# A change to a kernel

A Trainium2 kernel in raw Bass. Each change is traced through the code before it is run; then its result is given, and at the end why.

## The inputs

From the reference program:

~~~python
D_MODEL = 1024
BATCH = 1
SEQ = 256
DEPTH = 2
MOBA_HEADS = 8
HEAD_DIM = D_MODEL // MOBA_HEADS
ROT_DIM = HEAD_DIM // 4
ROPE_THETA = 500000.0
MOBA_BLOCK = 256
MOBA_TOPK = 3
MOBA_Q_CHUNK = 32
DSA_HEADS = 8
DSA_KV_HEADS = 2
DSA_TOPK_MAX = 256
DSA_Q_CHUNK = 128
IDX_HEADS = 8
IDX_DIM = 64
IDX_ROT_DIM = IDX_DIM // 4
D_FF = -(-8 * D_MODEL // (3 * 256)) * 256
MOBA_W = MOBA_HEADS * HEAD_DIM
DSA_QW = DSA_HEADS * HEAD_DIM
DSA_KVW = DSA_KV_HEADS * HEAD_DIM
IDX_QW = IDX_HEADS * IDX_DIM
IN_SIZES = (MOBA_W, MOBA_W, MOBA_W, DSA_QW, DSA_KVW, DSA_KVW, IDX_QW, IDX_DIM, IDX_HEADS, D_MODEL, D_MODEL)
N_IN = 3 * MOBA_W + DSA_QW + 2 * DSA_KVW + IDX_QW + IDX_DIM + IDX_HEADS + 2 * D_MODEL
N_MOD = 6
NORM_EPS = 1e-6
NEG_INF = -1e30
kernel_name = "hybrid_moba_dsa_gated_block"
_drawn_inputs = setup_inputs
def setup_inputs(seed: int = 0) -> dict:
    key = jax.random.key(seed)
    ks = jax.random.split(key, 16)
    f32 = jnp.float32
    x = jax.random.normal(ks[0], (BATCH, SEQ, D_MODEL), f32)
    c = jax.random.normal(ks[1], (BATCH, D_MODEL), f32)
    offset = jax.random.randint(ks[2], (BATCH, 1), 0, 4096, dtype=jnp.int32)
    positions = (offset + jnp.arange(SEQ, dtype=jnp.int32)[None, :]).astype(jnp.int32)
    def nrm(k, shape, fan_in):
        return jax.random.normal(k, shape, f32) * (fan_in ** -0.5)
    def gain(k):
        return 1.0 + 0.05 * jax.random.normal(k, (DEPTH, D_MODEL), f32)
    return {
        "x": x,
        "c": c,
        "positions": positions,
        "w_ada": nrm(ks[3], (DEPTH, D_MODEL, N_MOD * D_MODEL), D_MODEL),
        "b_ada": 0.01 * jax.random.normal(ks[4], (DEPTH, N_MOD * D_MODEL), f32),
        "g_pre_mix": gain(ks[5]),
        "g_post_mix": gain(ks[6]),
        "w_in": nrm(ks[7], (DEPTH, D_MODEL, N_IN), D_MODEL),
        "w_out": nrm(ks[8], (DEPTH, D_MODEL, D_MODEL), D_MODEL),
        "g_pre_ffn": gain(ks[9]),
        "g_post_ffn": gain(ks[10]),
        "w_gate": nrm(ks[11], (DEPTH, D_MODEL, D_FF), D_MODEL),
        "w_up": nrm(ks[12], (DEPTH, D_MODEL, D_FF), D_MODEL),
        "w_down": nrm(ks[13], (DEPTH, D_FF, D_MODEL), D_FF),
    }
def setup_inputs(seed=0):
    import zlib
    import numpy as np
    out = dict(_drawn_inputs(seed))
    spreads = {}
    factors = {}
    for name, (base, spread) in spreads.items():
        noise = np.random.default_rng([zlib.crc32(name.encode()), seed]).standard_normal(out[name].shape)
        drawn = base * np.exp(spread * noise) if base else spread * noise
        out[name] = __import__('jax').numpy.asarray(drawn.astype(out[name].dtype))
    for name, factor in factors.items():
        out[name] = (out[name] * factor).astype(out[name].dtype)
    return out
~~~

## The kernel

This version passes the check below. Parts that the changes do not touch are left out, as marked.

~~~python
from contextlib import ExitStack
import numpy as np
import concourse.bass as bass
from concourse import mybir
P = 128
D = 1024
SEQ = 256
DEPTH = 2
TT = SEQ // P
KT = D // P
DH = 128
HALF = DH // 4 // 2
IH, IDH = 8, 64
IHALF = IDH // 4 // 2
# ... lines 15 to 17 left out
EPS = 1e-6
# ... lines 19 to 23 left out
SMALL = IDH + IH
HALF_QI = IH * IDH // 2
FIRST_COLS = (SMALL + HALF_QI, HALF_QI)
N_CHUNK = 15
# ... lines 28 to 31 left out
OUT_UNIT = 1 + 2 * (N_CHUNK - 1)
FFN_UNIT = OUT_UNIT + KT // 2
UNITS = FFN_UNIT + 3 * N_FF
RAW, RING = 3, 5
PIECE = 1024
# ... lines 37 to 44 stand in the diff
I32 = mybir.dt.int32
ALU = mybir.AluOpType
ACT = mybir.ActivationFunctionType
SH1, SC1, GT1, SH2, SC2, GT2 = range(6)
def up_unit(j):
    return FFN_UNIT + (3 * j - 1 if j else 0)
# ... lines 51 to 59 stand in the diff
    rest, parts = 2 * np.pi, []
    for low in (9, 21, 33, 45):
        part = np.floor(rest * 2.0 ** low) / 2.0 ** low
# ... lines 63 to 65 left out
RSQRT_BITS = float(0x5F3759DF - 2 ** 22 - 2 ** 31)
NEWTON = 3
ROUND = 1.5 * 2.0 ** 23
PI_IN = 3.1415925
SPLITS = {2: [u + RING for u in (0, 1, 2)], 3: [u + RING for u in (3, 4)]} \
# ... lines 71 to 80 left out
        return (2, 3, 3, 2, 3, 2, 3, 2, 2, 2, 0), (4, 8)
    return (1, 1, 1, 1, 1, 1, 1, 1, 0, 0, 0), (9,)
# ... lines 83 to 89 stand in the diff
    (l, mid, of, t) for mid in (True, False) for t in range(TT) for of in ("yx" if mid or l + 1 < DEPTH else "y"))]
OWN_NORMS = [n for n, (l, _, of, t) in enumerate(NORMS) if of == "x"]
POOL_NORMS = [n for n in range(len(NORMS)) if n not in OWN_NORMS]
def last_norm(n):
# ... lines 94 to 100 stand in the diff
        def sem(name):
            return ctx.enter_context(nc.semaphore(name))
        ps = ctx.enter_context(nc.psum_tensor("ps", [P, 8, 512], F32))
        QKT, SCO, PTB, OUT = 4, 5, 6, 7
        sb("to_whole_kilobytes", [P, 224])
        raw = sb("raw", [P, RAW, UNIT])
        w_hi = sb("w_hi", [P, RING, UNIT], F32R)
# ... lines 108 to 110 left out
        t_hi = sb("t_hi", [P, KT, SEQ], F32R)
        t_lo = sb("t_lo", [P, KT, SEQ], F32R)
# ... lines 113 to 120 left out
        junk = hbuf[:, 2, :]
        kiw = sb("kiw", [P, TT, SMALL])
        kid = sb("kid", [P, TT, 2, IDH])
        kiT = sb("kiT", [P, SEQ])
        region = sb("region", [P, 4 * SEQ])
        c_rows = region[:, :]
        qiT = region[:, :].rearrange("p (b n) -> p b n", b=4)
        sx = region[:, 0:3 * P]
# ... lines 129 to 135 stand in the diff
        ffn_s = relu[:, :, 0:256]
        score = sb("score", [P, 3 * P])
        keep = sb("keep", [P, 3 * P])
        ffn_m = sb("ffn_m", [P, TT, 256])
        rope_a, rope_b = ffn_m[:, 0, :], ffn_m[:, 1, :]
        const = sb("const", [P, N_CONST])
        ident = const[:, 0:P]
        causal = const[:, P:4 * P]
        inv_freq = const[:, 4 * P:4 * P + HALF]
        ones = sb("ones", [P, P])
        pos = sb("pos", [P, TT], I32)
        cT = sb("cT", [P, KT])
        cs = sb("cs", [P, KT])
        cols = sb("cols", [P, 3, KT])
        first_scale = sb("first_scale", [P, KT])
        first_shift = sb("first_shift", [P, 2, KT])
        posf = sb("posf", [P, TT])
        ang = sb("ang", [P, 7, TT, HALF])
# ... lines 154 to 160 left out
        ssq = sb("ssq", [P, TT])
        rstd = sb("rstd", [P, TT])
        rms = sb("rms", [P, TT, 2])
# ... lines 164 to 167 left out
        s_const = sem("const_landed")
        s_x = sem("x_landed")
# ... lines 170 to 173 left out
        s_first = [sem(f"first_block_landed{i}") for i in range(FIRST_RING)]
# ... lines 175 to 179 left out
        s_ang = sem("angles")
# ... lines 181 to 183 left out
        s_own_rstd = sem("own_rstd_ready")
        s_cs = sem("silu_c")
        s_sin = sem("sines")
        s_hi = sem("hi_split")
        s_pj = sem("pj_copied")
# ... lines 189 to 194 left out
        s_sq = sem("squares_summed")
# ... lines 196 to 206 left out
        s_adause = sem("ada_used")
# ... lines 208 to 214 stand in the diff
        s_qT = sem("qk_turned")
        s_logit = sem("index_logits")
        s_sco = sem("scores")
        s_prT = sem("prob_turned")
        s_av = sem("head_out")
# ... lines 220 to 230 stand in the diff
        N_MM, N_ROPE, N_QT, N_TURN, N_SPLIT = 2 * N_CHUNK, N_CHUNK, N_CHUNK - 2, 12 + 2 * N_FF, 12 + 2 * N_FF
        first_at = (mixed[:, :, :].rearrange("p t n -> p (t n)"),
# ... lines 233 to 240 stand in the diff
            return {"h1": -4, "mix": 0, "h2": 4, "m": 8}[kind] + i + 1
        def is_head(c):
            return FIRST_HEAD <= c < N_CHUNK
# ... lines 244 to 254 left out
        def inverse_rms(engine, link, t, done):
            u, y, e = rms[:, t, 0:1], rstd[:, t:t + 1], rms[:, t, 1:2]
            link(engine.tensor_scalar(u, ssq[:, t:t + 1], EPS, 0.5, ALU.add, ALU.mult))
            link(engine.tensor_scalar(y.bitcast(I32), u.bitcast(I32), -0.5, RSQRT_BITS, ALU.mult, ALU.add))
            for step in range(NEWTON):
                link(engine.tensor_scalar(e, y, u, y, ALU.mult, ALU.mult))
                ins = engine.tensor_scalar(y, e, 1.5, y, ALU.subtract, ALU.mult)
                if step < NEWTON - 1:
                    link(ins)
            ins.then_inc(done, 1)
        def wait_rstd(eng, n):
            if n in OWN_NORMS:
                eng.wait_ge(s_own_rstd, OWN_NORMS.index(n) + 1)
            else:
                eng.wait_ge(s_rstd, POOL_NORMS.index(n) + 1)
        def wait_multiplied(eng, U):
            l, u = U // UNITS, U % UNITS
            if u in used_units[l]:
                eng.wait_ge(s_used, l * N_USED + used_units[l].index(u) + 1)
            elif u < OUT_UNIT:
                c = [chunk_units(l, c)[-1] for c in range(N_CHUNK)].index(u)
                eng.wait_ge(s_mm, l * N_MM + mm_no(c, 1))
# ... lines 277 to 283 left out
        block = ctx.enter_context(nc.Block())
        @block.sync
        def _(sp):
            pieces = [0]
            def load_unit(l, u):
# ... lines 289 to 291 left out
                if U >= RAW:
                    sp.wait_ge(s_lo, U - RAW + 1)
                n = unit_cols(U // UNITS, U % UNITS)
                sp.dma_start(raw[:, U % RAW, 0:n], w_stream[U // UNITS, U % UNITS, :, 0:n]).then_inc(s_raw[U % RAW], 16)
            def load_pieces(count):
                for _ in range(count):
                    n = pieces[0]
                    l, part = MADE[n // KT]
                    dst, landed, _ = piece_at(n)
                    if n >= ADA_RING:
                        sp.wait_ge(s_adause, n - ADA_RING + 1)
                    k = n % KT
# ... lines 304 to 312 stand in the diff
                    load_unit(0, i)
                    continue
                if i >= FIRST_RING:
                    sp.wait_ge(s_mod, i - FIRST_RING + 1)
                    sp.wait_ge(s_first_sh, i - FIRST_RING + 1)
                sp.dma_start(first_at[i % FIRST_RING], ada_first[i, :, :]).then_inc(s_first[i % FIRST_RING], 16)
# ... lines 319 to 341 left out
            for t in range(TT):
                for i in range(2):
                    sp.wait_ge(s_final, 2 * t + i + 1)
                    sp.dma_start(out[t, :, 512 * i:512 * i + 512],
                                 x[:, t, 512 * i:512 * i + 512]).then_inc(s_out, 16)
            sp.wait_ge(s_out, 2 * 16 * TT)
        @block.gpsimd
        def _(pool):
            links = [0]
            def link(ins):
                ins.then_inc(s_pool, 1)
                links[0] += 1
                pool.wait_ge(s_pool, links[0])
            zeroed = [0]
            def seed(buf, l, part, landed):
# ... lines 357 to 359 left out
                pool.dma_start(buf[0:1, :], b_ada[l:l + 1, part * D:(part + 1) * D]).then_inc(landed, 16)
            def reduce(n, i):
                pool.wait_ge(s_adause, KT * (n + 1))
                nc.gpsimd.partition_all_reduce(acc[:, :], tables[i][:, :], P, bass.bass_isa.ReduceOp.add).then_inc(s_reduced, 1)
# ... lines 364 to 413 left out
            pool.wait_ge(s_mod, KT)
            pool.wait_ge(s_first_sh, KT)
# ... lines 416 to 447 left out
        def _(act):
            def split_hi(l, u):
                U = l * UNITS + u
                if U >= DEPTH * UNITS:
                    return
                n = unit_cols(U // UNITS, U % UNITS)
                act.wait_ge(s_raw[U % RAW], 16 * (U // RAW + 1))
                if U >= RING:
                    wait_multiplied(act, U - RING)
# ... lines 457 to 463 stand in the diff
                    nc.scalar.activation(kiw[:, t, :], src[:, 0:SMALL], ACT.Copy)
                    nc.scalar.activation(pj[:, 1, t, 0:HALF_QI], src[:, SMALL:FIRST_COLS[0]], ACT.Copy).then_inc(s_pj, 1)
                    return
                dst = pj[:, c % 3, t, :]
                if c == 1:
                    nc.scalar.activation(dst[:, HALF_QI:2 * HALF_QI], src[:, 0:HALF_QI], ACT.Copy).then_inc(s_pj, 1)
                    return
                if c == 4:
                    act.wait_ge(s_iT, l * 3 + 3)
                elif c == 5:
                    act.wait_ge(s_qT, l * N_QT + 1)
                elif c > 5:
                    act.wait_ge(s_gated, l * HEADS + last_head(c - 3) + 1)
                if c == 2:
                    nc.scalar.activation(dst[:, 0:256], src[:, 0:256], ACT.Copy)
                    nc.scalar.activation(vb[:, t, :], src[:, 256:512], ACT.Copy).then_inc(s_pj, 1)
                elif not is_pair(c):
                    nc.scalar.activation(dst[:, 0:384], src[:, 0:384], ACT.Copy)
                    nc.scalar.activation(dst[:, 384:512], src[:, 384:512], ACT.Tanh, scale=0.5).then_inc(s_pj, 1)
                else:
                    d = dst.rearrange("p (h a n) -> p h a n", h=2, a=2)
                    q = src.rearrange("p (h a n) -> p h a n", h=2, a=2)
                    nc.scalar.activation(d[:, :, 0, :], q[:, :, 0, :], ACT.Copy)
                    nc.scalar.activation(d[:, :, 1, :], q[:, :, 1, :], ACT.Tanh, scale=0.5).then_inc(s_pj, 1)
# ... lines 488 to 498 left out
            def copy_probT(l, v):
# ... lines 500 to 504 left out
                nc.scalar.activation(probT, ps[:, PTB, 0:3 * P], ACT.Copy).then_inc(s_pT, 1)
            def copy_qkT(l, c):
                act.wait_ge(s_qT, l * N_QT + c - 1)
                if c == 2:
                    nc.scalar.activation(kbT[:, :], ps[:, QKT, :], ACT.Copy).then_inc(s_qkT, 1)
# ... lines 510 to 512 left out
                nc.scalar.activation(qkT[:, :], ps[:, QKT, :], ACT.Copy).then_inc(s_qkT, 1)
            def copy_index(l):
                act.wait_ge(s_iT, l * 3 + 1)
                nc.scalar.activation(kiT[:, :], ps[:, OUT, 0:SEQ], ACT.Copy).then_inc(s_iqk, 1)
                for i, bank in enumerate((QKT, PTB)):
                    act.wait_ge(s_iT, l * 3 + 2 + i)
                    nc.scalar.activation(region[:, 512 * i:512 * i + 512], ps[:, bank, :], ACT.Copy).then_inc(s_iqk, 1)
# ... lines 520 to 526 left out
            def act_hi(l, kind, i, dst, src):
                act.wait_ge(s_turn, l * N_TURN + turn_no(kind, i))
                nc.scalar.activation(dst, src, ACT.Copy).then_inc(s_act_hi, 1)
# ... lines 530 to 540 left out
            def sum_squares(n):
                l, mid, of, t = NORMS[n]
                count = 4 * l + (0 if mid else 2) + t + 1
                if of == "y":
                    act.wait_ge(s_y, count)
                elif l < 0:
                    act.wait_ge(s_x, 16)
                else:
                    act.wait_ge(s_xup, count)
                if n > 1:
                    wait_rstd(act, last_norm(n))
                if n:
                    act.wait_ge(s_sq, n)
                src = x[:, t, :] if of == "x" else ps[:, 2 * t:2 * t + 2, :].rearrange("p b n -> p (b n)")
                dst = junk if l >= 0 else ps[:, 0:2, :].rearrange("p b n -> p (b n)")
                nc.scalar.activation(dst, src, ACT.Square, scale=float(D) ** -0.5,
                                     accum_out=ssq[:, t:t + 1]).then_inc(s_sq, 1)
            def border(l, mid):
                to, kind = (l, "h2") if mid else (l + 1, "h1")
                own = [n for n, norm in enumerate(NORMS) if norm[:2] == (l, mid)]
                for n in own:
                    if l >= 0 and NORMS[n][2:] == ("x", 1):
                        h_hi(to, kind, 0)
                    sum_squares(n)
# ... lines 565 to 586 stand in the diff
                        split_hi(l, u)
                copy_chunk(l, 1, 0)
# ... lines 589 to 602 stand in the diff
                    if s in (3, 4):
# ... lines 604 to 606 left out
                    elif s - 1 < N_CHUNK:
# ... lines 608 to 610 left out
                    if s < N_CHUNK:
                        split_hi(l, SPLITS[s][-1])
                    if s >= N_CHUNK - 1:
                        mix_hi(l, s - N_CHUNK + 1)
                    if is_pair(s - 2):
                        softmax_exp(l, vhead(s - 2, 1))
                    if s >= N_CHUNK:
# ... lines 618 to 624 stand in the diff
                    ahead, behind = up_splits(j)
                    for u in ahead[:1]:
                        split_hi(l, u)
                    if j == 1:
                        m_hi_split(l, 0, 1)
                    for t in range(TT):
# ... lines 631 to 637 left out
                        nc.scalar.activation(ffn_s[:, t, :], ps[:, QKT + t, 0:256], ACT.Silu).then_inc(s_silu, 1)
# ... lines 639 to 645 left out
        def _(dve):
            links = [0]
            def link(ins):
                ins.then_inc(s_dve, 1)
                links[0] += 1
                dve.wait_ge(s_dve, links[0])
            def split_lo(l, u):
                U = l * UNITS + u
                if U >= DEPTH * UNITS:
                    return
                n = unit_cols(U // UNITS, U % UNITS)
                dve.wait_ge(s_hi, U + 1)
                nc.vector.tensor_tensor(w_lo[:, U % RING, 0:n], raw[:, U % RAW, 0:n],
                                        w_hi[:, U % RING, 0:n].bitcast(F32), ALU.subtract).then_inc(s_lo, 1)
            pieces = [0]
            def add_pieces(many):
                for _ in range(many):
# ... lines 663 to 667 left out
                    src, landed, count = piece_at(m)
                    dve.wait_ge(landed, count)
                    if m:
                        dve.wait_ge(s_adause, m)
# ... lines 672 to 677 stand in the diff
                if k:
                    dve.wait_ge(s_first_sh, k)
# ... lines 680 to 693 stand in the diff
                                        ALU.subtract).then_inc(s_first_lo, 1)
            def make_table(n):
                table, extra = ((gate_t, 0.0), (scale_t, 1.0))[(n - 1) % 2]
                dve.wait_ge(s_gain, 16 * n)
                nc.vector.scalar_tensor_tensor(out=table[:, :], in0=acc[:, :], scalar=extra, in1=table[:, :],
                                               op0=ALU.add, op1=ALU.mult).then_inc(s_table, 1)
            def rotate(src, dst, heads, width, cos, sin, done):
# ... lines 701 to 703 left out
                for t in range(TT):
# ... lines 705 to 707 left out
                    ins = nc.vector.tensor_tensor(b[:, t], src[:, t], sn, ALU.mult)
                link(ins)
                for t in range(TT):
# ... lines 711 to 715 left out
                    ins = nc.vector.tensor_tensor(x2, a1[:, :, half:], b1[:, :, 0:half], ALU.add)
                ins.then_inc(s_roped, 1)
                dve.wait_ge(s_roped, done)
            def rope(l, c):
                done = l * N_ROPE + c + 1
                if c == 0 and l == 0:
                    dve.wait_ge(s_rope_t, 1)
                dve.wait_ge(s_pj, l * N_MM + (3 if c == 0 else 2 * c + 2))
                if c == 0:
# ... lines 725 to 727 left out
                    src = kiw[:, :, 0:2 * IHALF].rearrange("p t (h w) -> p t h w", h=1)
# ... lines 729 to 752 left out
            def gate_head(l, c, b):
# ... lines 754 to 761 left out
                cols = slice(h * DH, (h + 1) * DH)
                for t in range(TT):
                    dst = gtmp[:, t, :] if merge else mixed[:, t, cols]
                    ins = nc.vector.scalar_tensor_tensor(out=dst, in0=ps[:, OUT, t * P:(t + 1) * P],
                                                         scalar=rinv[:, t:t + 1], in1=gates[:, t, :],
                                                         op0=ALU.mult, op1=ALU.mult)
                if merge:
                    link(ins)
                    ins = nc.vector.tensor_tensor(mixed[:, :, cols], mixed[:, :, cols], gtmp, ALU.add)
                ins.then_inc(s_gated, 1)
                dve.wait_ge(s_gated, l * HEADS + v + 1)
            def add_index(l, i):
                dve.wait_ge(s_relu, 4 * l + i + 1)
                for b in range(2):
                    for t, cols in enumerate((slice(0, P), slice(P, 3 * P))):
                        first = i == 0 and b == 0
                        ins = nc.vector.scalar_tensor_tensor(
# ... lines 779 to 811 left out
            def normed(l, mid, t):
                n = NORMS.index((l, mid, "x", t))
                if n in OWN_NORMS:
                    dve.wait_ge(s_sq, n + 1)
                    inverse_rms(nc.vector, link, t, s_own_rstd)
                wait_rstd(dve, n)
                dve.wait_ge(s_dve, made[t])
                for i in range(2):
                    cols = slice(512 * i, 512 * i + 512)
                    shift = shift_t[:, cols]
                    nc.vector.scalar_tensor_tensor(out=hbuf[:, t, cols], in0=hbuf[:, t, cols],
                                                   scalar=rstd[:, t:t + 1], in1=shift,
                                                   op0=ALU.mult, op1=ALU.add).then_inc(s_h, 1)
            def gated(l, mid, t):
                dve.wait_ge(s_sq, NORMS.index((l, mid, "y", t)) + 1)
                nc.vector.tensor_tensor(hbuf[:, t, :], ps[:, 2 * t:2 * t + 2, :].rearrange("p b n -> p (b n)"),
                                        gate_t[:, :], ALU.mult).then_inc(s_dve, 1)
                links[0] += 1
                made[t] = links[0]
            def added(l, mid, t):
                wait_rstd(dve, NORMS.index((l, mid, "y", t)))
                dve.wait_ge(s_dve, made[t])
                if not mid and l + 1 == DEPTH:
                    for i in range(2):
                        cols = slice(512 * i, 512 * i + 512)
                        nc.vector.scalar_tensor_tensor(out=x[:, t, cols], in0=hbuf[:, t, cols], scalar=rstd[:, t:t + 1],
                                                       in1=x[:, t, cols], op0=ALU.mult, op1=ALU.add).then_inc(s_final, 1)
                    return
                nc.vector.scalar_tensor_tensor(out=x[:, t, :], in0=hbuf[:, t, :], scalar=rstd[:, t:t + 1],
                                               in1=x[:, t, :], op0=ALU.mult, op1=ALU.add).then_inc(s_xup, 1)
                dve.wait_ge(s_xup, 4 * l + (0 if mid else 2) + t + 1)
            made = [0, 0]
            def border(l, mid):
                to, kind = (l, "h2") if mid else (l + 1, "h1")
                more = to < DEPTH
                gated(l, mid, 0)
                added(l, mid, 0)
                if more:
                    dve.wait_ge(s_table, 4 * l + (2 if mid else 4))
                    scaled(0)
                    dve.wait_ge(s_shift, 2 * l + (1 if mid else 2))
                    normed(l, mid, 0)
                gated(l, mid, 1)
                if more:
                    h_lo(to, kind, 0)
                added(l, mid, 1)
                if more:
                    scaled(1)
                    normed(l, mid, 1)
# ... lines 861 to 887 stand in the diff
                        split_lo(l, u)
                    add_pieces(sum(MIX_PIECES[1]))
                for s in range(2, N_CHUNK + 1):
# ... lines 891 to 894 left out
                    if s - 1 < N_CHUNK:
                        rope(l, s - 1)
                    if s in (3, 4):
# ... lines 898 to 904 stand in the diff
                    if s in TOP_STEPS:
# ... lines 906 to 935 left out
                for j in range(N_FF):
# ... lines 937 to 943 left out
                    for t in range(TT):
# ... lines 945 to 950 left out
                        nc.vector.tensor_tensor(ffn_m[:, t, :], ffn_s[:, t, :], ps[:, QKT + t, 256:512],
                                                ALU.mult).then_inc(s_m, 1)
# ... lines 953 to 963 left out
        def _(pe):
            def product(dst, hi, lo, w_h, w_l, first, last):
                nc.tensor.matmul(dst, hi, w_h, start=first, stop=False)
                nc.tensor.matmul(dst, hi, w_l, start=False, stop=False)
                return nc.tensor.matmul(dst, lo, w_h, start=False, stop=last)
            def project(l, c, t, between=None):
                units = chunk_units(l, c)
                cols = FIRST_COLS[c] if c < 2 else 512
                bank = (c % 2) + 2 * t
                if c < 2:
                    pe.wait_ge(s_xup, 4 * l - 1 + t)
                elif c == 2:
                    pe.wait_ge(s_pj, l * N_MM + 1 + 2 * t)
                else:
                    pe.wait_ge(s_pj, l * N_MM + mm_no(c - 2, t))
                per = KT // len(units)
                for k in range(KT):
                    if c == 0 and k % 4 == 0:
                        pe.wait_ge(s_act_lo, l * N_SPLIT + turn_no("h1", 2 * t + k // 4))
                    U = l * UNITS + units[k // per]
                    if t == 0 and k % per == 0:
                        pe.wait_ge(s_lo, U + 1)
                    a = (k % per) * cols
                    ins = product(ps[:, bank, 0:cols], t_hi[:, k, t * P:(t + 1) * P], t_lo[:, k, t * P:(t + 1) * P],
                                  w_hi[:, U % RING, a:a + cols], w_lo[:, U % RING, a:a + cols], k == 0, k == KT - 1)
                    if t == 1 and k == per - 1 < KT - 1:
                        ins.then_inc(s_used, 1)
                    if between and k == KT // 2 - 1:
                        between()
                ins.then_inc(s_mm, 1)
# ... lines 994 to 1008 left out
            def turn(dst, blocks, signal):
                for i, blk in enumerate(blocks):
                    ins = nc.tensor.transpose(dst[:, i * P:(i + 1) * P], blk, ident)
                ins.then_inc(signal, 1)
            def turn_h(l, kind, t):
                for i in range(2):
                    pe.wait_ge(s_h, 8 * l - (4 if kind == "h1" else 0) + 2 * t + i + 1)
                    if t:
                        pe.wait_ge(s_act_lo, l * N_SPLIT + turn_no(kind, i))
# ... lines 1018 to 1025 stand in the diff
                                          for j in range(2) for t in range(TT)], s_iT)
            def turn_qk(l, c):
                pe.wait_ge(s_roped, l * N_ROPE + c + 1)
                if c == 2:
                    pe.wait_ge(s_iqk, 3 * l + 2)
                else:
                    pe.wait_ge(s_qkT, l * N_QT + c - 2)
                step = 2 if is_pair(c) else 1
                turn(ps[:, QKT, :], [pj[:, c % 3, t, step * j * P:(step * j + 1) * P]
                                     for j in range(2) for t in range(TT)], s_qT)
            def index_logits(l, i):
# ... lines 1037 to 1044 stand in the diff
                        ins = nc.tensor.matmul(ps[:, bank, t * P:(2 * t + 1) * P],
                                               qiT[rows, i, t * P:(t + 1) * P], kiT[rows, 0:(t + 1) * P],
                                               start=True, stop=True)
                ins.then_inc(s_logit, 1)
            def scores(l, c, b):
# ... lines 1050 to 1061 left out
                nc.tensor.matmul(ps[:, SCO, P:3 * P], q[:, P:SEQ], k, start=True, stop=True).then_inc(s_sco, 1)
# ... lines 1063 to 1081 left out
                nc.tensor.matmul(ps[:, OUT, P:2 * P], probT[:, 2 * P:3 * P], val[:, 1, :],
                                 start=False, stop=True).then_inc(s_av, 1)
# ... lines 1084 to 1103 stand in the diff
                if k == 0:
                    pe.wait_ge(s_xn, TT)
# ... lines 1106 to 1153 stand in the diff
                    pe.wait_ge(s_qkT, l * N_QT + N_QT - 1 + i)
                if i:
                    pe.wait_ge(s_act_lo, l * N_SPLIT + turn_no("mix", i - 1))
                turn(ps[:, QKT, :],
                     [mixed[:, t, (2 * i + k) * P:(2 * i + k + 1) * P] for k in range(2) for t in range(TT)], s_turn)
            def out_unit(l, i, t, between=None):
                pe.wait_ge(s_act_lo, l * N_SPLIT + turn_no("mix", i))
                if i == 0:
                    pe.wait_ge(s_pj, l * N_MM + mm_no(N_CHUNK - 1, t))
# ... lines 1163 to 1190 left out
            for l in range(DEPTH):
                if l:
                    fill(SCO, t_hi[:, 0, 0:P], t_hi[:, 0:2, :], 2 * SEQ, FFN_FILL)
                    turn_h(l, "h1", 0)
                    fill(SCO, m_hi[:, 0, 0, 0:P], m_hi[:, 0, :, :], 2 * SEQ, TURN_FILL)
                    project(l, 0, 0)
# ... lines 1197 to 1212 stand in the diff
                    if s == 2:
                        turn_index(l)
                    elif s - 1 < N_CHUNK:
                        turn_qk(l, s - 1)
# ... lines 1217 to 1260 left out
                        down_chunk(l, j - 1, 1)
# ... lines 1262 to 1268 stand in the diff
    w_in, w_out, w_gate, w_up, w_down = map(f, (w_in, w_out, w_gate, w_up, w_down))
    sizes = (D, D, D, D, KV_HEADS * DH, KV_HEADS * DH, IH * IDH, IDH, IH, D, D)
    qa, ka, va, qb, kb, vb, qi, ki, wi, ga, gb, end = np.concatenate([[0], np.cumsum(sizes)])
    head = lambda base, h: list(range(base + h * DH, base + (h + 1) * DH))
    chunks = [list(range(ki, wi + IH)) + list(range(qi, qi + HALF_QI)), list(range(qi + HALF_QI, qi + 2 * HALF_QI)),
              list(range(kb, kb + 512))]
    chunks += [head(qb, h) + head(gb, h) + head(qb, h + 1) + head(gb, h + 1) if dsa
# ... lines 1276 to 1296 left out
    ada_first = np.concatenate([
        part(w_ada, SC1).reshape(KT, P, KT, P).transpose(2, 1, 0, 3).reshape(KT, P, D),
        part(w_ada, SH1).reshape(D, KT, P).transpose(1, 2, 0)], axis=2)
    const = np.zeros((P, N_CONST), np.float32)
    const[:, 0:P] = np.eye(P)
    past = np.arange(P)[None, :] <= np.arange(P)[:, None]
    const[:, P:2 * P] = np.where(past, 0.0, NEG)
    const[:, 3 * P:4 * P] = np.where(past, 0.0, NEG)
    const[:, 4 * P:] = (THETA ** (-np.arange(HALF) / HALF)).astype(np.float32)
    return {
        "x_in": f(x).reshape(TT, P, D).transpose(1, 0, 2),
# ... lines 1308 to 1313 stand in the diff
        "b_ada": f(b_ada),
        "gains": np.stack([f(g_pre_mix), f(g_post_mix), f(g_pre_ffn), f(g_post_ffn)]),
        "w_stream": stream,
# ... lines 1317 to 1327 left out
~~~

## The check

Each version is built for the chip and then run in the instruction-level simulator with its race detector on. The run must end, and the outputs must be finite and agree with the reference within bounds. A version can fail by a data race, a semaphore race, a deadlock, NaN or inf, wrong values, a read of memory that it has not written, or a refusal by the build. The simulator fills memory that was never written with NaN and refuses most reads of bytes that still belong to an earlier tile. The race detector takes semaphore waits and drains, with what follows from them, as order. Queue order serves between TensorE's matmuls and transposes, except in the row-tile case below; on another engine it does not order a compute instruction's write after an earlier compute instruction's read, whatever the distance. It also counts as data races, when nothing orders them, two engines on one PSUM bank and 32-partition quadrant, reads included; two matmuls from different row tiles of one tiling mode into one bank and quadrant; and two Pool instructions in which different Q7 cores both read or both write the same 16 partitions, the cores being counted from each operand's start partition. A wait on an engine's compute instruction covers its earlier compute instructions. Most reads of SBUF or PSUM bytes last written under another tensor's name are refused, padding included.

## Change 1, to the kernel above

~~~diff
--- before.py
+++ after.py
@@ -37,8 +37,8 @@
 PARTS = 6
 ADA_RING = 2
 FIRST_RING = 3
-FIRST_ORDER = ((0, False), (0, True), (1, False), (1, True), (2, False), (2, True), (3, False), (3, True),
-               (4, False), (4, True), (5, False), (6, False), (7, False))
+FIRST_ORDER = ((0, False), (0, True), (1, False), (1, True), (2, False), (3, False), (2, True), (4, False),
+               (5, False), (6, False), (3, True), (7, False), (4, True))
 N_CONST = P + 3 * P + HALF
 F32 = mybir.dt.float32
 F32R = mybir.dt.float32r
@@ -51,9 +51,9 @@
 def down_unit(j):
     return FFN_UNIT + (3 * j + 4 if j < N_FF - 1 else 3 * j + 2)
 def chunk_units(l, c):
-    if c > 2:
+    if c > 1:
         return [2 * c - 1, 2 * c]
-    return ([0, 3], [1], [2, 4])[c] if l == 0 else ([0, 1], [2], [3, 4])[c]
+    return ([0, 2], [1])[c] if l == 0 else ([0, 1], [2])[c]
 def unit_cols(l, u):
     return KT // 2 * FIRST_COLS[0] if u in chunk_units(l, 0) else UNIT
 def two_pi_parts():
@@ -83,7 +83,8 @@
 def up_splits(j):
     ahead = [OUT_UNIT + 2 + RING, OUT_UNIT + 3 + RING] if j == 0 else [down_unit(j - 2) + RING] if j > 1 else []
     return ahead, [up_unit(j) + RING, up_unit(j) + 1 + RING]
-FIRST_FILL = (16, 10, 10, 8)
+FIRST_SPLIT = (0, 1, 3, 6)
+FIRST_FILL = (30, 4, 4)
 MIXER_FILL, FFN_FILL, TURN_FILL = 16, 23, 4
 TURN_AT = 7
 NORMS = [(-1, False, "x", t) for t in range(TT)] + [n for l in range(DEPTH) for n in (
@@ -94,7 +95,7 @@
     return max((m for m in range(n) if NORMS[m][3] == NORMS[n][3]), default=None)
 ATTENDED = [(dsa, h + b) for dsa, h in HEAD_CHUNKS for b in range(1 + dsa)]
 HEADS = len(ATTENDED)
-def hybrid_decoder_trunk(nc, x_in, c_in, pos_in, const_in, cols_in, ada_first, w_ada, b_ada, gains, w_stream, out):
+def hybrid_decoder_trunk(nc, x_in, c_in, pos_in, const_in, c_row, cols_in, ada_first, w_ada, b_ada, gains, w_stream, out):
     with ExitStack() as ctx:
         def sb(name, shape, dt=F32):
             return ctx.enter_context(nc.sbuf_tensor(name, shape, dt))
@@ -129,7 +130,6 @@
         prob = region[:, 3 * P:6 * P]
         qkT = sb("qkT", [P, 512])
         kbT = sb("kbT", [P, 512])
-        wide_c = (qkT, kbT)
         vb = sb("vb", [P, TT, 256])
         relu = sb("relu", [P, 2, 3 * P])
         probT = relu[:, 0, :]
@@ -208,7 +208,6 @@
         s_table = sem("table_made")
         s_dve = sem("dve_chain")
         s_ones = sem("ones_set")
-        s_wide = sem("wide_c_made")
         s_mm = sem("projected")
         s_used = sem("unit_used")
         s_iT = sem("index_turned")
@@ -220,11 +219,12 @@
         s_turn = sem("act_turned")
         s_y = sem("sublayer_out")
         s_up = sem("up_projected")
-        s_c_wide = sem("c_spread")
-        s_c_rows = sem("c_rows_copied")
+        s_c_row = sem("c_row_landed")
+        s_c_rows = sem("silu_c_rows")
         s_mod = sem("first_scale_summed_and_x_turned")
         s_xn = sem("x_normed")
         s_first_sh = sem("first_shift_summed")
+        s_first_cols = sem("first_scale_and_shift_ready")
         s_first_h = sem("first_h_made")
         s_first_hi = sem("first_hi_split")
         s_first_lo = sem("first_lo_split")
@@ -233,8 +233,6 @@
                     wide_t[:, 0:2, :].rearrange("p t n -> p (t n)"), wide_t[:, 2:4, :].rearrange("p t n -> p (t n)"))
         def piece_at(n):
             return ada[:, n % ADA_RING, :], s_ada[n % ADA_RING], 16 * (n // ADA_RING + 1)
-        def first_bank(c, t):
-            return 4 + t if c == 2 else c + 2 * t
         def mm_no(c, t):
             return 2 * t + c + 1 if c < 2 else 2 * c + t + 1
         def turn_no(kind, i):
@@ -304,9 +302,10 @@
                     sp.dma_start(dst, w_ada[l, k * P:(k + 1) * P, part * D:(part + 1) * D]).then_inc(landed, 16)
                     pieces[0] += 1
             sp.dma_start(cT[:], c_in).then_inc(s_c, 16)
+            sp.dma_start(x[:, :, :], x_in).then_inc(s_x, 16)
+            sp.dma_start(c_rows, c_row.broadcast_to([P, D])).then_inc(s_c_row, 16)
             sp.dma_start(const[:], const_in).then_inc(s_const, 16)
             sp.dma_start(pos[:], pos_in).then_inc(s_const, 16)
-            sp.dma_start(x[:, :, :], x_in).then_inc(s_x, 16)
             sp.dma_start(cols[:, :, :], cols_in).then_inc(s_cols, 16)
             for i, is_unit in FIRST_ORDER:
                 if is_unit:
@@ -457,7 +456,7 @@
                 nc.scalar.activation(w_hi[:, U % RING, 0:n], raw[:, U % RAW, 0:n], ACT.Copy).then_inc(s_hi, 1)
             def copy_chunk(l, c, t):
                 act.wait_ge(s_mm, l * N_MM + mm_no(c, t))
-                src = ps[:, first_bank(c, t) if l == 0 and c < 3 else (c % 2) + 2 * t, :]
+                src = ps[:, (c % 2) + 2 * t, :]
                 if c < 2 and l:
                     act.wait_ge(s_turn, l * N_TURN + turn_no("h1", 3))
                 if c == 0:
@@ -565,22 +564,27 @@
                 if l >= 0 and to < DEPTH:
                     h_hi(to, kind, 1)
             def first_hi(k):
+                act.wait_ge(s_first_cols, k + 1)
+                if k > 1:
+                    act.wait_ge(s_first_lo, k - 1)
+                nc.scalar.activation(ffn_m[:, k % 2, :], ps[:, QKT + k % 4, 0:SEQ], ACT.Identity,
+                                     bias=first_shift[:, 1, k:k + 1], scale=first_scale[:, k:k + 1]).then_inc(s_first_h, 1)
                 act.wait_ge(s_first_h, k + 1)
                 nc.scalar.activation(t_hi[:, k, :], ffn_m[:, k % 2, :], ACT.Copy).then_inc(s_first_hi, 1)
             act.wait_ge(s_c, 16)
             nc.scalar.activation(cs[:, :], cT[:, :], ACT.Silu).then_inc(s_cs, 1)
-            act.wait_ge(s_c_wide, 1)
-            nc.scalar.activation(c_rows, ps[:, PTB:PTB + 2, :].rearrange("p b n -> p (b n)"), ACT.Copy).then_inc(s_c_rows, 1)
-            border(-1, False)
+            sum_squares(0)
+            act.wait_ge(s_c_row, 16)
+            nc.scalar.activation(c_rows, c_rows, ACT.Silu).then_inc(s_c_rows, 1)
             for k in range(KT):
-                if k in (0, 2, 3, 4, 5):
-                    split_hi(0, (0, 2, 3, 4, 5).index(k))
+                if k in FIRST_SPLIT:
+                    split_hi(0, FIRST_SPLIT.index(k))
+                if k == KT // 2:
+                    act.wait_ge(s_ang, 1)
+                    nc.scalar.activation(ang[:, 4:6], ang[:, 2:4], ACT.Sin).then_inc(s_sin, 1)
                 first_hi(k)
-            act.wait_ge(s_ang, 1)
-            nc.scalar.activation(ang[:, 4:6], ang[:, 2:4], ACT.Sin).then_inc(s_sin, 1)
+            split_hi(0, RING - 1)
             for l in range(DEPTH):
-                if l == 0:
-                    split_hi(l, RING)
                 copy_chunk(l, 0, 0)
                 if l:
                     for u in range(RAW, RING):
@@ -589,14 +593,11 @@
                 for s in range(2, N_CHUNK + 3):
                     if s == 2:
                         copy_chunk(l, 0, 1)
-                    if s - 1 < N_CHUNK and (l or s != 3):
+                    if s - 1 < N_CHUNK:
                         copy_chunk(l, s - 1, 1)
-                    if s == 2 and l == 0:
-                        copy_chunk(l, 2, 0)
-                        copy_chunk(l, 2, 1)
                     if is_pair(s - 3):
                         copy_probT(l, vhead(s - 3, 1))
-                    for u in SPLITS[s][1 if s == 2 and l == 0 else 0:-1]:
+                    for u in SPLITS[s][:-1]:
                         split_hi(l, u)
                     if is_head(s - 2):
                         softmax_exp(l, vhead(s - 2))
@@ -618,7 +619,7 @@
                         split_hi(l, SPLITS[s][-1])
                     if s in (3, 4):
                         rectify(l, 2 * (s - 3) + 1)
-                    if s < N_CHUNK and (l or s > 2):
+                    if s < N_CHUNK:
                         copy_chunk(l, s, 0)
                 border(l, True)
                 for j in range(N_FF):
@@ -672,6 +673,29 @@
                     nc.vector.scalar_tensor_tensor(out=buf[:, :], in0=src, scalar=cs[:, k:k + 1],
                                                    in1=buf[:, :], op0=ALU.mult, op1=ALU.add).then_inc(s_adause, 1)
                     pieces[0] += 1
+            def first_rms():
+                tiles = [(rms[:, t, 0:1], rstd[:, t:t + 1], rms[:, t, 1:2], ssq[:, t:t + 1]) for t in range(TT)]
+                done = [0, 0]
+                def linked(t, ins):
+                    ins.then_inc(s_dve, 1)
+                    links[0] += 1
+                    done[t] = links[0]
+                for t, (u, y, e, sq) in enumerate(tiles):
+                    linked(t, nc.vector.tensor_scalar(u, sq, EPS, 0.5, ALU.add, ALU.mult))
+                for t, (u, y, e, sq) in enumerate(tiles):
+                    dve.wait_ge(s_dve, done[t])
+                    linked(t, nc.vector.tensor_scalar(y.bitcast(I32), u.bitcast(I32), -0.5, RSQRT_BITS, ALU.mult, ALU.add))
+                for step in range(NEWTON):
+                    for t, (u, y, e, sq) in enumerate(tiles):
+                        dve.wait_ge(s_dve, done[t])
+                        linked(t, nc.vector.tensor_scalar(e, y, u, y, ALU.mult, ALU.mult))
+                    for t, (u, y, e, sq) in enumerate(tiles):
+                        dve.wait_ge(s_dve, done[t])
+                        ins = nc.vector.tensor_scalar(y, e, 1.5, y, ALU.subtract, ALU.mult)
+                        if step < NEWTON - 1:
+                            linked(t, ins)
+                        else:
+                            ins.then_inc(s_own_rstd, 1)
             def first_h(k):
                 block = first_at[k % FIRST_RING]
                 dve.wait_ge(s_first[k % FIRST_RING], 16 * (k // FIRST_RING + 1))
@@ -680,14 +704,11 @@
                 nc.vector.tensor_tensor_reduce(junk, block[:, D:], c_rows, 1.0, 0.0, ALU.mult, ALU.add,
                                                first_shift[:, 0, k:k + 1]).then_inc(s_first_sh, 1)
                 dve.wait_ge(s_mod, k + 1)
-                bank = PTB + k % 2
-                nc.vector.tensor_scalar(first_scale[:, k:k + 1], ps[:, bank, SEQ:SEQ + 1], cols[:, 1, k:k + 1],
+                nc.vector.tensor_scalar(first_scale[:, k:k + 1], ps[:, QKT + k % 4, SEQ:SEQ + 1], cols[:, 1, k:k + 1],
                                         cols[:, 0, k:k + 1], ALU.add, ALU.mult)
                 dve.wait_ge(s_first_sh, k + 1)
-                link(nc.vector.tensor_tensor(first_shift[:, 1, k:k + 1], first_shift[:, 0, k:k + 1], cols[:, 2, k:k + 1],
-                                             ALU.add))
-                nc.vector.tensor_scalar(ffn_m[:, k % 2, :], ps[:, bank, 0:SEQ], first_scale[:, k:k + 1],
-                                        first_shift[:, 1, k:k + 1], ALU.mult, ALU.add).then_inc(s_first_h, 1)
+                nc.vector.tensor_tensor(first_shift[:, 1, k:k + 1], first_shift[:, 0, k:k + 1], cols[:, 2, k:k + 1],
+                                        ALU.add).then_inc(s_first_cols, 1)
             def first_lo(k):
                 dve.wait_ge(s_first_hi, k + 1)
                 nc.vector.tensor_tensor(t_lo[:, k, :], ffn_m[:, k % 2, :], t_hi[:, k, :].bitcast(F32),
@@ -861,27 +882,23 @@
                     h_lo(to, kind, 1)
             nc.vector.memset(ones[:, :], 1.0).then_inc(s_ones, 1)
             dve.wait_ge(s_ones, 1)
-            dve.wait_ge(s_cs, 1)
-            for k in range(KT):
-                ins = nc.vector.tensor_scalar(wide_c[k // 4][:, (k % 4) * P:(k % 4 + 1) * P], ones[:, :],
-                                              cs[:, k:k + 1], None, ALU.mult)
-            ins.then_inc(s_wide, 1)
+            dve.wait_ge(s_x, 16)
+            nc.vector.tensor_tensor_reduce(junk, x[:, 1, :], x[:, 1, :], 1.0 / D, 0.0, ALU.mult, ALU.add,
+                                           ssq[:, 1:2]).then_inc(s_sq, 1)
             dve.wait_ge(s_cols, 16)
             link(nc.vector.tensor_scalar(cols[:, 1, :], cols[:, 1, :], 1.0, None, ALU.add))
+            dve.wait_ge(s_sq, TT)
+            first_rms()
             for t in range(TT):
-                dve.wait_ge(s_sq, t + 1)
-                inverse_rms(nc.vector, link, t, s_own_rstd)
                 wait_rstd(dve, t)
                 nc.vector.tensor_scalar(hbuf[:, t, :], x[:, t, :], rstd[:, t:t + 1], None, ALU.mult).then_inc(s_xn, 1)
             dve.wait_ge(s_c_rows, 1)
             for k in range(KT):
                 first_h(k)
-                if k == 0:
-                    split_lo(0, 0)
+                if k in FIRST_SPLIT:
+                    split_lo(0, FIRST_SPLIT.index(k))
                 first_lo(k)
-                if k in (1, 2, 3, 4):
-                    split_lo(0, k)
-            split_lo(0, RING)
+            split_lo(0, RING - 1)
             for l in range(DEPTH):
                 if l:
                     for u in range(RAW, RING):
@@ -898,7 +915,7 @@
                         add_index(l, 2 * (s - 3))
                     if is_head(s - 3):
                         gate_head(l, s - 3, 0)
-                    for u in SPLITS[s][1 if s == 2 and l == 0 else 0:-1]:
+                    for u in SPLITS[s][:-1]:
                         split_lo(l, u)
                     if s in MIX_PIECES:
                         add_pieces(MIX_PIECES[s][0])
@@ -1018,8 +1035,6 @@
                     turn(ps[:, PTB + i, :], [hbuf[:, t, (4 * i + k) * P:(4 * i + k + 1) * P] for k in range(4)], s_turn)
             def turn_index(l):
                 pe.wait_ge(s_roped, l * N_ROPE + 2)
-                if l == 0:
-                    pe.wait_ge(s_pj, mm_no(2, 0))
                 turn(ps[:, OUT, :], [kid[:, t, :, :].rearrange("p a n -> p (a n)") for t in range(TT)], s_iT)
                 for i, bank in enumerate((QKT, PTB)):
                     turn(ps[:, bank, :], [pj[:, 1, t, (2 * i + j) * P:(2 * i + j + 1) * P]
@@ -1037,8 +1052,6 @@
                 pe.wait_ge(s_iqk, 3 * l + 3)
                 if i:
                     pe.wait_ge(s_relu, 4 * l + i)
-                elif l == 0:
-                    pe.wait_ge(s_pj, mm_no(2, 1))
                 for b, bank in enumerate((SCO, OUT)):
                     rows = slice(IDH * b, IDH * (b + 1))
                     for t in range(TT):
@@ -1084,20 +1097,11 @@
             def fill(bank, stationary, moving, cols, count):
                 for _ in range(count):
                     nc.tensor.matmul(ps[:, bank, 0:cols], stationary, moving, start=True, stop=True)
-            def spread_c():
-                pe.wait_ge(s_wide, 1)
-                pe.wait_ge(s_const, 32)
-                for k in range(KT):
-                    ins = nc.tensor.matmul(ps[:, PTB + k // 4, (k % 4) * P:(k % 4 + 1) * P],
-                                           wide_c[k // 4][:, (k % 4) * P:(k % 4 + 1) * P], ident, start=True, stop=True)
-                ins.then_inc(s_c_wide, 1)
             def first_block(k):
-                block, bank = first_at[k % FIRST_RING], PTB + k % 2
+                block, bank = first_at[k % FIRST_RING], QKT + k % 4
                 pe.wait_ge(s_first[k % FIRST_RING], 16 * (k // FIRST_RING + 1))
-                if k > 1:
-                    pe.wait_ge(s_first_h, k - 1)
-                elif k == 0:
-                    pe.wait_ge(s_c_rows, 1)
+                if k > 3:
+                    pe.wait_ge(s_first_h, k - 3)
                 for i in range(KT):
                     nc.tensor.matmul(ps[:, bank, SEQ:SEQ + 1], block[:, i * P:(i + 1) * P], cs[:, i:i + 1],
                                      start=i == 0, stop=i == KT - 1)
@@ -1106,48 +1110,40 @@
                 turn(ps[:, bank, :], [hbuf[:, t, k * P:(k + 1) * P] for t in range(TT)], s_mod)
             def first_product(c, t, k):
                 units = chunk_units(0, c)
-                cols = FIRST_COLS[c] if c < 2 else 512
+                cols = FIRST_COLS[c]
                 per = KT // len(units)
                 u = units[k // per]
                 pe.wait_ge(s_lo, u + 1)
                 pe.wait_ge(s_first_lo, k + 1)
                 a = (k % per) * cols
-                ins = product(ps[:, first_bank(c, t), 0:cols], t_hi[:, k, t * P:(t + 1) * P], t_lo[:, k, t * P:(t + 1) * P],
+                ins = product(ps[:, c + 2 * t, 0:cols], t_hi[:, k, t * P:(t + 1) * P], t_lo[:, k, t * P:(t + 1) * P],
                               w_hi[:, u % RING, a:a + cols], w_lo[:, u % RING, a:a + cols], k == 0, k == KT - 1)
                 if k == KT - 1:
                     ins.then_inc(s_mm, 1)
                 elif t == 1 and k == per - 1:
                     ins.then_inc(s_used, 1)
-            def first_products(ks, chunks):
-                for k in ks:
-                    for these in ((0, 1), (2,)):
-                        for t in range(TT):
-                            for c in these:
-                                if c in chunks:
-                                    first_product(c, t, k)
+            def first_products(k, chunks):
+                for t in range(TT):
+                    for c in chunks:
+                        first_product(c, t, k)
             def first_phase():
-                spread_c()
+                pe.wait_ge(s_ones, 1)
                 fill(2, ones[:, :], ones[:, :], P, FIRST_FILL[0])
+                pe.wait_ge(s_cs, 1)
+                pe.wait_ge(s_const, 32)
                 first_block(0)
-                fill(5, ones[:, :], ones[:, :], P, FIRST_FILL[1])
+                fill(3, ones[:, :], ones[:, :], P, FIRST_FILL[1])
                 first_block(1)
-                first_products((0,), (0,))
-                fill(5, ones[:, :], ones[:, :], P, FIRST_FILL[2])
+                fill(3, ones[:, :], ones[:, :], P, FIRST_FILL[2])
+                first_products(0, (0,))
                 first_block(2)
-                first_products((1,), (0,))
-                first_products((0, 1), (1,))
-                fill(5, ones[:, :], ones[:, :], P, FIRST_FILL[3])
-                first_block(3)
-                first_products((2,), (0, 1))
-                first_products((0, 1, 2), (2,))
-                first_block(4)
-                first_products((3,), (0, 1, 2))
-                first_block(5)
-                first_products((4,), (0, 1, 2))
-                first_block(6)
-                first_products((5,), (0, 1, 2))
-                first_block(7)
-                first_products((6, 7), (0, 1, 2))
+                first_products(1, (0,))
+                first_products(0, (1,))
+                first_products(1, (1,))
+                for k in range(3, KT):
+                    first_block(k)
+                    first_products(k - 1, (0, 1))
+                first_products(KT - 1, (0, 1))
             def turn_mixed(l, i):
                 pe.wait_ge(s_gated, l * HEADS + 1 + max(v for v, (_, h) in enumerate(ATTENDED) if h // 2 == i))
                 if i < 2:
@@ -1197,16 +1193,8 @@
                     project(l, 1, 0, lambda: turn_h(l, "h1", 1))
                     project(l, 0, 1)
                     project(l, 1, 1)
-                else:
-                    project(l, 3, 0)
-                    turn_index(l)
-                    project(l, 3, 1, lambda: index_logits(l, 0))
-                    turn_qk(l, 2)
-                    index_logits(l, 1)
-                for s in range(2 if l else 4, N_CHUNK + 2):
-                    if l == 0 and s == 4:
-                        project(l, s, 0, lambda: index_logits(l, 2))
-                    elif s < N_CHUNK:
+                for s in range(2, N_CHUNK + 2):
+                    if s < N_CHUNK:
                         project(l, s, 0)
                     else:
                         out_unit(l, s - N_CHUNK, 0)
@@ -1262,7 +1250,7 @@
                 down_chunk(l, N_FF - 1, 0)
                 for j in (N_FF - 2, N_FF - 1):
                     down_chunk(l, j, 1)
-_INS = ("x_in", "c_in", "pos_in", "const_in", "cols_in", "ada_first", "w_ada", "b_ada", "gains", "w_stream")
+_INS = ("x_in", "c_in", "pos_in", "const_in", "c_row", "cols_in", "ada_first", "w_ada", "b_ada", "gains", "w_stream")
 def laid_out(x, c, positions, w_ada, b_ada, g_pre_mix, g_post_mix, w_in, w_out, g_pre_ffn, g_post_ffn,
              w_gate, w_up, w_down):
     f = lambda a: np.asarray(a)
@@ -1308,6 +1296,7 @@
         "c_in": f(c).reshape(KT, P).T,
         "pos_in": f(positions).reshape(TT, P).T,
         "const_in": const,
+        "c_row": np.ascontiguousarray(f(c)).reshape(1, D),
         "cols_in": np.stack([column(f(g_pre_mix)[0]), column(part(b_ada, SC1)), column(part(b_ada, SH1))], axis=1),
         "ada_first": ada_first,
         "w_ada": f(w_ada),
~~~

### Trace

1. Hunks in order.
- `FIRST_ORDER`: loads interleaved anew, units 0..4 and blocks 0..7.
- `chunk_units`: layer 0 becomes c0 [0,2], c1 [1], c2 [3,4].
- Constants: `FIRST_SPLIT`, `FIRST_FILL`.
- New input `c_row`; `wide_c` and `s_wide` go; `s_c_wide` gives way to `s_c_row`; `s_first_cols` is added; `first_bank` goes.
- SP: x earlier, `c_row` broadcast into `region`.
- ACT: `copy_chunk` bank, `first_hi` writes `ffn_m`, Silu over `c_rows`, only `sum_squares(0)`, Sin at k=4, splits moved.
- DVE: `first_rms`, sum of squares of tile 1 into `junk`, `first_h` without the `ffn_m` write, splits moved.
- PE: four banks 4..7 in `first_block`, chunk 2 out of the first phase, fills in banks 2 and 3, layer 0 joins the common loop.
- Host: `c_row` in `_INS` and the dictionary.

2. New operand `c_row`: host shape (1,1024); `c_row.broadcast_to([P, D])` goes into `region`, 4*256=1024 columns, so sizes agree. A DMA source may repeat. ACT waits `s_c_row, 16` before the in-place Silu, then increments `s_c_rows`; DVE waits `s_c_rows, 1` before `first_h(0)`. `_INS` and the signature both place it after `const_in`. Whether the AP has `broadcast_to` shows in no printed line; it remains a small unknown.

3. Does `cs` still have a wait for each reader? PE has `pe.wait_ge(s_cs, 1)`, with `s_const, 32` for `ident`. DVE lost its own wait, but `add_pieces` follows the `s_c_rows` wait, and ACT made `cs` before that Silu. The wait covers earlier ACT instructions.

4. Can `s_sq` be met by the wrong increment? ACT's `sum_squares(0)` and DVE's reduce each add 1, unordered. The first wait is DVE's `s_sq, TT` = 2, which needs both. The third increment is `sum_squares(2)`, which itself waits for 2. No printed wait asks for 1: `normed` and `gated` start from n ≥ 2. Values agree: ACT squares x*D^-0.5, DVE uses scale 1.0/D on x*x. The columns are `ssq[:,0]` and `ssq[:,1]`; both engines wait `s_x, 16`.

5. `first_rms` by hand. The `cols` link sets links to 1; u0, u1 give done=[2,3]. y0 waits 2 and gives 4, y1 waits 3 and gives 5. Step 0: e0 waits 4, e1 waits 5, done=[6,7]; y0 waits 6, y1 waits 7, done=[8,9]. The last step increments `s_own_rstd` twice in DVE order, and `wait_rstd(dve, t)` asks for 1 and 2. Every read follows a wait on the newest writer, including the WAR on `e`. Three sign flips from the negative `RSQRT_BITS` start match `inverse_rms`. `links` keeps count for later `link` calls.

6. `junk` (hbuf slot 2): DVE writes it in the early reduce, then in `first_h(0)`. Between them stands `s_sq, TT`. For k>0 the wait `s_first_sh, k` separates writes. ACT's `sum_squares(0)` targets PSUM banks 0 and 1, not `junk`.

7. Banks 0 and 1: does ACT's Square meet PE? The fills use bank 2 (30 times) and bank 3 (8 times). The first write of bank 0 is `first_product(0,0,0)`, after `s_first_lo, 1`, which comes after `s_first_hi, 1`, an ACT instruction later than the Square. Ordered. The bank 3 fills all precede chunk 1, tile 1, which starts with start=True.

8. Banks 4..7. `first_block(k)` uses 4+k%4. Trip 4 reuses bank 4 and waits `s_first_h, 1`; trip 7 reuses bank 7 and waits 4, so block 3 is finished. ACT increments `s_first_h` after reading the transposed columns, and ACT waited `s_first_cols, k+1`, so DVE's read of column SEQ is over as well. DVE waits `s_mod, k+1`, PE's last write there. ACT reading bank k while DVE reads bank k+1, or PE writes it, concerns different banks.

9. `first_hi`: ACT Identity with `bias=first_shift[:, 1, k:k + 1]` and `scale=first_scale[:, k:k + 1]` is func(scale*in+bias) with [128,1] operands, PSUM in and SBUF out; legal. `first_shift[:,1,k]` carries the `s_first_cols` increment and `first_scale` comes earlier on DVE. The slot `ffn_m[:, k % 2]` at k=2 waits `s_first_lo, 1`, at k=7 waits 6, meaning block 5 was read. Its own read follows `s_first_h, k+1`. `rope_a` later overwrites `ffn_m` after `s_pj`, which follows PE products that waited `s_first_lo, 8`.

10. Cycle hunt over the first phase. SP: b0,u0,b1,u1,b2,b3(s_mod 1),u2,b4(2),b5(3),b6(4),u3(s_lo 1),b7(5),u4(s_lo 2). ACT and DVE split unit 0 at k=0, 1 at k=1, 2 at k=3, 3 at k=6, 4 after the loop. PE at k=2 products needs s_lo 2 and s_first_lo 2, given by trip 1, whose `s_mod, 2` is issued earlier. Products of 4 need s_lo 3, given at trip 3. ACT's split precedes its `first_hi` and DVE's `first_h` precedes its `split_lo`, so neither waits on the other's later work. No cycle.

11. Sin at k=4 waits `s_ang, 1`. If its producer stood after `pool.wait_ge(s_mod, KT)`, PE's products of 4 would hang. The producing line is left out, so this is not shown either way.

12. Layer 0 counts. Last products run (0,0),(1,0),(0,1),(1,1), so s_mm 1..4 equals `mm_no`. Unit 0 is 4*328 columns, unit 2 likewise by `unit_cols`, unit 1 is 8*256=2048. Unit 5 waits unit 0 through `s_used` 1, if the left-out `used_units` follows `chunk_units`; unit 6 waits s_mm 4; unit 7 waits s_mm 3. `SPLITS[2]` is 5,6,7 and starts at index 0 now, while the early `split_hi(l, RING)` is gone, so each unit is split once.

13. `project(0,2,0)` waits `s_pj` 1 for bank 0, tile 1 waits 3 for bank 2; `copy_chunk` reads (c%2)+2t, the same. s_lo 4 and 5 come from trip 6 and the split after the loop. ACT copies (0,0),(1,0),(0,1),(1,1),(2,0), so these values are exact.

14. Waits dropped in `turn_index` and `index_logits` guarded chunk 2 in banks 4 and 5. Chunk 2 now sits in 0 and 2. First-phase readers of 4..7 precede `s_roped, 2`, because rope waits `s_pj` and DVE's `first_lo(7)` waited on ACT. `kbT` and `qkT` are written by `copy_qkT` before use.

15. Weighing: no printed line yields a fault. The riskiest new access is ACT's read of banks 4..7 and write of `ffn_m`, closed by `act.wait_ge(s_first_cols, k + 1)`, `act.wait_ge(s_first_lo, k - 1)` and `pe.wait_ge(s_first_h, k - 3)`. The remaining doubt is `s_ang` and the left-out unit lists. The forecast is a pass.

Verdict before the run: it passes the check (chance of passing: 86 in 100).

### Result

The version passed the check.

## Why change 1 passed

A near version failed with a data race:

~~~text
PsumBankConflict: PSUM bank conflict (core 0): Activation WRITE(ps) and the earlier PE WRITE(ps) both use PSUM bank 0, partitions 0-31, and nothing orders them: the earlier instruction is PE instruction #20 and engine Activation is only synchronized with PE instructions through #0.
Prior Instruction I-4185 :  PE Matmult out=[dt.float32@ps_set:[[4096, 128], [1, 128]]] in=[dt.float32@ones_set:[[128, 128], [1, 128]], dt.float32@ones_set:[[128, 128], [1, 128]]] start_tensor_calc=True stop_tensor_calc=True tile_size=(128, 128) tile_position=(0, 0) 
[cut]
~~~

From that version to this one:

~~~diff
--- before.py
+++ after.py
@@ -1129,11 +1129,11 @@
             def first_phase():
                 pe.wait_ge(s_ones, 1)
-                fill(0, ones[:, :], ones[:, :], P, FIRST_FILL[0])
+                fill(2, ones[:, :], ones[:, :], P, FIRST_FILL[0])
                 pe.wait_ge(s_cs, 1)
                 pe.wait_ge(s_const, 32)
                 first_block(0)
-                fill(1, ones[:, :], ones[:, :], P, FIRST_FILL[1])
+                fill(3, ones[:, :], ones[:, :], P, FIRST_FILL[1])
                 first_block(1)
-                fill(1, ones[:, :], ones[:, :], P, FIRST_FILL[2])
+                fill(3, ones[:, :], ones[:, :], P, FIRST_FILL[2])
                 first_products(0, (0,))
                 first_block(2)
~~~

The weak point is PSUM banks 0 and 1. ACT's `sum_squares(0)` has l = -1, so its Square writes `ps[:, 0:2, :]`; it waits only for `s_x`, and nothing it waits on follows PE work. Meanwhile PE starts 30 matmuls after `s_ones` alone. `fill(2, ones[:, :], ones[:, :], P, FIRST_FILL[0])` puts them in bank 2, and the two later fills of 4 go to bank 3, so the unordered streams never share a bank.

The near version used banks 0 and 1. Its message names an Activation write and PE instruction #20, a 128-column matmul of `ones`, both in bank 0, with ACT synchronised only through PE #0. The PE side is a first fill; the ACT side is that Square, the only printed ACT write to `ps`. The near version's bank 1 fills were ordered behind the Square: they follow `first_block(0)`, where PE waits `s_xn, TT`, which DVE increments only after its wait `s_sq, TT`. Only the first fill raced.

The deciding rule is in the check and the PSUM page: two engines on one bank and quadrant need an order. PE's own first write to bank 0, `first_product(0, 0, 0)`, has one: it waits for `s_first_lo`, after `s_first_hi`, which ACT increments after the Square. The earlier kernel filled banks 2 and 5.

On a chip. No chip run of this version is shown, and a pass in the simulator leaves that open.

The trace in hindsight. The forecast was right. Step 7 decided it: it asked whether ACT's Square meets PE in banks 0 and 1, put the 30 and 8 fills in banks 2 and 3, and ordered PE's first bank 0 product behind the Square. Step 15 named the banks 4..7 accesses as riskiest, while the near run broke in bank 0. The pass settles three doubts for the simulator: `broadcast_to` in step 2, the left-out producer of `s_ang` in step 11, and the left-out `used_units` in step 12, on which those steps rested.

To carry over. When dummy warm-up matmuls are moved or their earlier waits removed, list each other engine's PSUM reads and writes that no semaphore orders against them, scratch outputs of an accumulating activation included, and compare banks.
